# A change to a kernel

A Trainium2 kernel in raw Bass. Each change is traced through the code before it is run; then its result is given, and at the end why.

## The inputs

From the reference program:

~~~python
D_MODEL = 1024
BATCH = 1
SEQ = 256
DEPTH = 2
DEC_BATCH = 8
DEC_SEQ = 1
PAST_LEN = 1024
PAGE_SIZE = 128
N_POOL_LAYERS = (DEPTH + 1) // 2
N_NSA_LAYERS = DEPTH // 2
POOL_WINDOWS = (2, 4, 8, 16)
N_POOL_GROUPS = len(POOL_WINDOWS)
POOL_GROUP = D_MODEL // N_POOL_GROUPS
POOL_BUF = max(POOL_WINDOWS) - 1
N_HEADS = 16
HEAD_DIM = D_MODEL // N_HEADS
N_KV_HEADS = 4
GQA = N_HEADS // N_KV_HEADS
CMP_BLOCK = 32
SLC_BLOCK = 64
SLC_TOPK = 16
WINDOW = 512
Q_BLOCK = 64
N_BRANCH = 3
KV_W = N_KV_HEADS * HEAD_DIM
Q_W = N_HEADS * HEAD_DIM
NSA_IN_COLS = Q_W + 6 * KV_W + N_BRANCH * N_HEADS
FORCE_BONUS = 1000.0
D_FF = 3584
N_EXPERTS = 8
TOP_K = 2
EPS = 1e-6
NEG = -1e30
kernel_name = 'pool_nsa_hybrid_decode_step'
_drawn_inputs = setup_inputs
def setup_inputs(seed: int = 0) -> dict:
    key = jax.random.key(seed)
    k = jax.random.split(key, 24)
    f32 = jnp.float32
    n_pages = PAST_LEN // PAGE_SIZE
    n_used = DEC_BATCH * n_pages
    n_phys = n_used + n_used // 4
    win_buf = min(WINDOW, PAST_LEN)
    def nrm(kk, shape, s):
        return jax.random.normal(kk, shape, f32) * s
    page_table = jax.random.permutation(k[5], n_phys)[:n_used].astype(jnp.int32).reshape(DEC_BATCH, n_pages)
    return {
        'x_prompt': nrm(k[0], (BATCH, SEQ, D_MODEL), 1.0),
        'x_sample': nrm(k[1], (DEC_BATCH, DEC_SEQ, D_MODEL), 1.0),
        'state_pool': nrm(k[2], (N_POOL_LAYERS, DEC_BATCH, POOL_BUF, D_MODEL), 1.0),
        'cache_kv': nrm(k[3], (N_NSA_LAYERS, n_phys, PAGE_SIZE, 4, N_KV_HEADS, HEAD_DIM), 1.0),
        'state_win': nrm(k[4], (N_NSA_LAYERS, DEC_BATCH, win_buf, 2, N_KV_HEADS, HEAD_DIM), 1.0),
        'page_table': page_table,
        'norm_mix': 1.0 + nrm(k[6], (DEPTH, D_MODEL), 0.05),
        'w_pool': nrm(k[7], (N_POOL_LAYERS, N_POOL_GROUPS, POOL_GROUP, POOL_GROUP), POOL_GROUP ** -0.5),
        'pool_scale': 0.5 + nrm(k[8], (N_POOL_LAYERS, D_MODEL), 0.05),
        'w_nsa_in': nrm(k[9], (N_NSA_LAYERS, D_MODEL, NSA_IN_COLS), D_MODEL ** -0.5),
        'w_cmp_k': (1.0 + nrm(k[10], (N_NSA_LAYERS, CMP_BLOCK, N_KV_HEADS), 0.1)) / CMP_BLOCK,
        'w_cmp_v': (1.0 + nrm(k[11], (N_NSA_LAYERS, CMP_BLOCK, N_KV_HEADS), 0.1)) / CMP_BLOCK,
        'w_nsa_out': nrm(k[12], (N_NSA_LAYERS, Q_W, D_MODEL), Q_W ** -0.5),
        'norm_ffn': 1.0 + nrm(k[13], (DEPTH, D_MODEL), 0.05),
        'w_ffn_gate': nrm(k[14], (N_POOL_LAYERS, D_MODEL, D_FF), D_MODEL ** -0.5),
        'w_ffn_up': nrm(k[15], (N_POOL_LAYERS, D_MODEL, D_FF), D_MODEL ** -0.5),
        'w_ffn_down': nrm(k[16], (N_POOL_LAYERS, D_FF, D_MODEL), D_FF ** -0.5),
        'w_router': nrm(k[17], (N_NSA_LAYERS, D_MODEL, N_EXPERTS), D_MODEL ** -0.5),
        'w_moe_gate': nrm(k[18], (N_NSA_LAYERS, N_EXPERTS, D_MODEL, D_FF), D_MODEL ** -0.5),
        'w_moe_up': nrm(k[19], (N_NSA_LAYERS, N_EXPERTS, D_MODEL, D_FF), D_MODEL ** -0.5),
        'w_moe_down': nrm(k[20], (N_NSA_LAYERS, N_EXPERTS, D_FF, D_MODEL), D_FF ** -0.5),
        'norm_final': 1.0 + nrm(k[21], (D_MODEL,), 0.05),
    }
def setup_inputs(seed=0):
    import zlib
    import numpy as np
    out = dict(_drawn_inputs(seed))
    spreads = {}
    factors = {'w_cmp_k': 8.0, 'w_cmp_v': 6.163}
    for name, (base, spread) in spreads.items():
        noise = np.random.default_rng([zlib.crc32(name.encode()), seed]).standard_normal(out[name].shape)
        drawn = base * np.exp(spread * noise) if base else spread * noise
        out[name] = __import__('jax').numpy.asarray(drawn.astype(out[name].dtype))
    for name, factor in factors.items():
        out[name] = (out[name] * factor).astype(out[name].dtype)
    return out
~~~

## The kernel

This version passes the check below. Parts that the changes do not touch are left out, as marked.

~~~python
from contextlib import ExitStack
import numpy as np
import concourse.bass as bass
from concourse import mybir
F32 = mybir.dt.float32
I32 = mybir.dt.int32
ALU = mybir.AluOpType
ACT = mybir.ActivationFunctionType
AX = mybir.AxisListType.X
P = 128
D = 1024
NC = D // P
TP = 256
TS = 8
T = TP + TS
EPS = 1e-6
NEG = -1e30
POOL_WINDOWS = (2, 4, 8, 16)
POOL_BUF = 15
NH, NKV, GQA, HD = 16, 4, 4, 64
KVW = NKV * HD
QW = NH * HD
PAST = 1024
PAGE = 128
NPAGE = PAST // PAGE
CMP = 32
NCMP_P = TP // CMP
NCMP_D = PAST // CMP
SLC = 64
NSLC_D = PAST // SLC
WIN = 512
FORCE = 1000.0
SCALE = HD ** -0.5
DFF = 3584
NE = 8
FG = 512
NG = DFF // FG
FS = FG // P
NSLOT = 7
TILE = NC * FG
CAP = T // 3
NTC = 3
MAXI = NE + 8
EXPERT_TILES = 3 * NG
USES_BEFORE = 4
SLOPES = np.exp2(-8.0 * np.arange(1, NH + 1, dtype=np.float32) / NH).astype(np.float32)
# ... lines 47 to 85 left out
def const_columns():
    at, cols = 0, {}
    for name, a in constants().items():
        cols[name] = (at, a.shape[1])
        at += a.shape[1]
    return cols, at
class Steps:
    def __init__(self, eng, sem):
        self.eng, self.sem, self.n, self.per, self.it = eng, sem, 0, 0, None
    def __call__(self, ins):
        ins.then_inc(self.sem, 1)
        self.n += 1
    def settle(self):
        if self.it is None:
            self.eng.wait_ge(self.sem, self.n)
        else:
            self.eng.wait_ge(self.sem, self.it * self.per + self.n)
    def loop(self, it, per):
        self.it, self.per, self.start = it, per, self.n
    def end(self):
        assert self.n - self.start == self.per, (self.n - self.start, self.per)
        self.it = None
def bc(ap, axis, n):
    shape = list(ap.shape)
    shape.insert(axis, n)
    return ap.unsqueeze(axis).to_broadcast(shape)
def build(nc, x_prompt, x_sample, state_pool, cache_kv, state_win, page_table, norm_mix, w_pool, pool_scale,
# ... lines 113 to 117 left out
    with ctx:
        def sb(name, shape, dt=F32):
            return ctx.enter_context(nc.sbuf_tensor(name, shape, dt))
        def sem(name):
            return ctx.enter_context(nc.semaphore(name))
        mm = nc.tensor.matmul
        tr = nc.tensor.transpose
# ... lines 125 to 127 left out
        def K(name, rows=P):
            a, n = cols[name]
            return cst[0:rows, a:a + n]
        ident = K("ident")
        ones = K("ones")
        ring = sb("ring", [P, NSLOT, TILE])
        xT = sb("xT", [P, NC, T])
# ... lines 135 to 140 left out
        rms = sb("rms", [P, T])
        rstd = sb("rstd", [P, T])
        pages = sb("pages", [1, TS * NPAGE], I32)
        wn = sb("wn", [P, 2, NKV])
        wcT = sb("wcT", [NKV, 2, CMP])
        wkT = sb("wkT", [P, 2, 2, CMP])
        wb = sb("wb", [P, 2, NKV, 4])
        AR = 15800
        arena = sb("arena", [P, AR])
        banks = ctx.enter_context(nc.psum_tensor("banks", [P, 8, 512], F32))
        def carve(base, *sizes):
            out, at = [], 0
            for n in sizes:
                out.append(base[:, at:at + n])
                at += n
            assert at <= base.shape[1], (at, base.shape)
            return out
        early = ring[:, 5:7, :].rearrange("p s n -> p (s n)")
        x_nat_f, xs_nat, st_nat, wpool_f, stT_f = carve(early, 2 * D, D, D, 2 * D, NC * TS * POOL_BUF)
# ... lines 160 to 164 left out
        sq = sq_f.rearrange("p (c t) -> p c t", c=NC)
# ... lines 166 to 179 left out
        KC_, VC_, KS_, VS_, KW_, VW_ = range(6)
# ... lines 181 to 195 left out
        KT = kt_f.rearrange("p (s t) -> p s t", s=2)
# ... lines 197 to 200 left out
        PR = PR_f.rearrange("p (s r t) -> p s r t", s=4, r=2)
        PT = PT_f.rearrange("p (s t) -> p s t", s=3)
        pst = pst_f.rearrange("p (s n r) -> p s n r", s=4, n=4)
        NEG_MAX, SUM, INV_SUM, WEIGHT = range(4)
# ... lines 205 to 224 left out
        eps = sb("eps", [P, 1])
        consts_in, vecs_in, xin, xsin, states_in, wpool_in, router_in, wgates_in, wcmp_in, pages_in = (
            sem(n) for n in ("consts_in", "vecs_in", "xin", "xsin", "states_in", "wpool_in", "router_in", "wgates_in",
                             "wcmp_in", "pages_in"))
# ... lines 229 to 231 left out
        xt_ps, xt_act, xt_dve, st_ps, st_sb, vec_ps, vec_sb, wkT_ps, wkT_sb, wb_ready = (
            sem(n) for n in ("xt_ps", "xt_act", "xt_dve", "st_ps", "st_sb", "vec_ps", "vec_sb", "wkT_ps", "wkT_sb",
                             "wb_ready"))
        sq_ready, ms_ready, rms_ready, h_ready = (sem(n) for n in ("sq_ready", "ms_ready", "rms_ready", "h_ready"))
        po_ps, po_sb, pooled, mixed, pool_added = (sem(n) for n in ("po_ps", "po_sb", "pooled", "mixed", "pool_added"))
        gu_ps, silu_done, hid_done, down_ps, ffn_added = (sem(n) for n in (
            "gu_ps", "silu_done", "hid_done", "down_ps", "ffn_added"))
# ... lines 239 to 249 left out
        vcn_ps, vcn_sb, pdt_ps, pdt_sb, od_ps, od_sb, wo_ps, wo_added = (sem(n) for n in (
            "vcn_ps", "vcn_sb", "pdt_ps", "pdt_sb", "od_ps", "od_sb", "wo_ps", "wo_added"))
# ... lines 252 to 255 left out
        gt_ps, gt_sb, yn_sb, so_ps, so_added, yt_ps, yt_sb = (sem(n) for n in (
            "gt_ps", "gt_sb", "yn_sb", "so_ps", "so_added", "yt_ps", "yt_sb"))
# ... lines 258 to 263 left out
        N_PROJ = 21
        UNITS = 6 * TS
        def slot_view(s, shape):
            if shape == "up":
                return ring[:, s, :].rearrange("p (c f) -> p c f", c=NC)
            return ring[:, s, :].rearrange("p (q n) -> p q n", q=FS)
        def extra(s):
            return 16 if s in (O_TILE0 % NSLOT, (O_TILE0 + 1) % NSLOT) else 0
        def wait_tile(eng, t):
            eng.wait_ge(tile_in[t % NSLOT], 16 * (t // NSLOT + 1) + (16 if t >= O_TILE0 else 0))
        def wait_expert_tile(eng, i, j):
            s, u = j % NSLOT, j // NSLOT
            eng.wait_ge(tile_in[s], i * (16 * 3) + (16 * (USES_BEFORE + u + 1) + extra(s)))
        def ffn_tile(wg, wu, wd, j):
            g, kind = divmod(j, 3)
            if kind < 2:
                w = (wg, wu)[kind]
                return w.rearrange("(c p) f -> p c f", p=P)[:, :, g * FG:(g + 1) * FG], "up"
            return wd.rearrange("(q p) n -> p q n", p=P)[:, g * FS:(g + 1) * FS, :], "down"
        def kb_value(n):
            return sum(16 * (4 if m < 2 * TS else 9) for m in range(n % 3, n + 1, 3))
        GCOL = QW + 6 * KVW
# ... lines 286 to 288 left out
        def _(sp):
# ... lines 290 to 334 left out
            sp.wait_ge(pages_in, 16)
            def load_pages(b, half, dst, c0, c1, done):
                for n in range(4):
                    at = b * NPAGE + half * 4 + n
                    pid = sp.value_load(pages[0:1, at:at + 1], min_val=0, max_val=cache_kv.shape[1] - 1)
                    src = cache_kv[0, bass.ds(pid, 1)].rearrange("o t s k d -> (o t) (s k d)")
                    sp.dma_start(dst[:, n], src[:, c0:c1]).then_inc(done, 16)
            def expert_tile(i, j, weights):
                s = j % NSLOT
                if j >= NSLOT or not isinstance(i, int):
                    g, kind = divmod(j - NSLOT if j >= NSLOT else j + 2 * NSLOT, 3)
                    back = 0 if j >= NSLOT else NG
                    sp.wait_ge(mgu_ps if kind < 2 else mdn_ps, i * NG + (g + 1 - back))
                src, shape = ffn_tile(*weights, j)
                sp.dma_start(slot_view(s, shape), src).then_inc(tile_in[s], 16)
# ... lines 350 to 381 left out
            def dyn(w, e):
                return w[0, bass.ds(e, 1)].rearrange("o a b -> (o a) b")
# ... lines 384 to 397 left out
        def _(gp):
            for s, w in enumerate((w_cmp_k, w_cmp_v)):
                for q in range(4):
                    gp.dma_start(wn[CMP * q:CMP * (q + 1), s, :], w[0]).then_inc(wcmp_in, 16)
            with nc.allow_non_contiguous_dma(reason="256 numbers"):
                for s, w in enumerate((w_cmp_k, w_cmp_v)):
                    gp.dma_start(wcT[:, s, :], w[0].rearrange("c k -> k c")).then_inc(wcmp_in, 16)
            gp.dma_start(new_pool_sample[0, :, 0:POOL_BUF - 1], state_pool[0, :, 1:POOL_BUF]).then_inc(stored, 16)
            gp.wait_ge(po_sb, 2)
            gp.dma_start(new_pool_prompt[0, 0], pool_out[0:POOL_BUF, :]).then_inc(stored, 16)
            gp.dma_start(new_pool_sample[0, :, POOL_BUF - 1], pool_out[POOL_BUF:POOL_BUF + TS, :]).then_inc(stored, 16)
            gp.wait_ge(mixed, NC)
            gp.wait_ge(stored, 16 * 3)
            gp.memset(qz_f, 0.0).then_inc(qz_zero, 1)
            gp.memset(qa_f, 0.0).then_inc(qz_zero, 1)
            gp.memset(kcz_f, 0.0).then_inc(qz_zero, 1)
            gp.wait_ge(nat_act, 5)
            gp.wait_ge(nat_dve, 4)
            for j in range(2):
                rows = slice(j * P, (j + 1) * P)
                gp.dma_start(new_kv_prompt[0, 0, rows].rearrange("t s k d -> t (s k d)"), kvn[:, j, 0:4 * KVW]
                             ).then_inc(stored, 16)
                gp.dma_start(new_win_prompt[0, 0, rows].rearrange("t s k d -> t (s k d)"), kvn[:, j, 4 * KVW:]
                             ).then_inc(stored, 16)
            gp.dma_start(new_kv_sample[0].rearrange("b q s k d -> (b q) (s k d)"), kvs[0:TS, 0:4 * KVW]
                         ).then_inc(stored, 16)
            gp.dma_start(new_win_sample[0, :, WIN - 1].rearrange("b s k d -> b (s k d)"), kvs[0:TS, 4 * KVW:]
                         ).then_inc(stored, 16)
            gp.wait_ge(yt_sb, 6)
            gp.dma_start(y_prompt[0].rearrange("(j p) d -> p j d", p=P), yout[:, 0:2, :]).then_inc(stored, 16)
            gp.dma_start(y_sample.rearrange("b q d -> (b q) d"), yout[0:TS, 2, :]).then_inc(stored, 16)
        @block.tensor
        def _(pe):
            def norm_sums(k):
                for half in range(2):
                    pe.wait_ge(sq_ready, 2 * k + half + 1)
                    for c in range(4 * half, 4 * half + 4):
                        last = mm(banks[:, 7, 0:T], ones, sq[:, c], start=(c == 0), stop=(c == NC - 1))
                last.then_inc(ms_ready, 1)
            def h_chunk(k, c):
                pe.wait_ge(h_ready, NC * k + c + 1)
            def keep_clock(n, bank):
                for _ in range(n):
                    mm(banks[:, bank, :], ones, cst[:, 0:512], start=True, stop=True)
            pe.wait_ge(consts_in, 16)
            pe.wait_ge(xin, 16)
            pe.wait_ge(xsin, 16)
            for c in range(NC):
                for j in range(2):
                    tr(banks[:, c, j * P:(j + 1) * P], x_nat[:, j, c * P:(c + 1) * P], ident)
                tr(banks[:, c, TP:T], xs_nat[0:TS, c * P:(c + 1) * P], ident[0:TS, 0:TS]).then_inc(xt_ps, 1)
            pe.wait_ge(vecs_in, 6 * 16)
            pe.wait_ge(xt_dve, 3)
            tr(banks[:, 2, 0:48], vec_rows[:, :], ident[0:48, 0:48]).then_inc(vec_ps, 1)
            pe.wait_ge(xt_act, 4)
            norm_sums(0)
            pe.wait_ge(wcmp_in, 10 * 16)
            for a in range(2):
                last = mm(banks[:, 4, 64 * a:64 * (a + 1)], K("k_rows", NKV)[:, P * a:P * (a + 1)],
                          wcT[:, :, :].rearrange("k s c -> k (s c)"), start=True, stop=True)
            last.then_inc(wkT_ps, 1)
            n_state = TS * POOL_BUF
            pe.wait_ge(states_in, 16)
            for c in range(NC):
                last = tr(banks[:, c // 4, (c % 4) * n_state:(c % 4 + 1) * n_state],
                          st_nat[0:n_state, c * P:(c + 1) * P], ident[0:n_state, 0:n_state])
                if c % 4 == 3:
                    last.then_inc(st_ps, 1)
            pe.wait_ge(xt_dve, 4)
            for c in range(NC):
                h_chunk(0, c)
                last = tr(banks[0:POOL_BUF + TS, 5 + c // 4, (c % 4) * P:(c % 4 + 1) * P],
                          hT[:, c, TP - POOL_BUF:T], ident)
                if c % 4 == 3:
                    last.then_inc(po_ps, 1)
            pe.wait_ge(wpool_in, 4 * 16)
            pe.wait_ge(st_sb, 2)
            pe.wait_ge(vec_sb, 1)
            pe.wait_ge(wkT_sb, 1)
            pe.wait_ge(po_sb, 2)
            for g in range(4):
                pe.wait_ge(pooled, g + 1)
                for e in range(2):
                    for c in range(2):
                        last = mm(banks[:, 2 * g + e, 0:T], wpool[:, g, c, e * P:(e + 1) * P], pl[:, 2 * g + c],
                                  start=(c == 0), stop=(c == 1))
                    last.then_inc(mixed, 1)
            norm_sums(1)
            def dense_up(g):
                for s in range(FS):
                    u = FS * g + s
                    if u >= 2:
                        pe.wait_ge(hid_done, u - 1)
                    for kind in range(2):
                        t = 3 * g + kind
                        if s == 0:
                            wait_tile(pe, t)
                        w = slot_view(t % NSLOT, "up")
                        for c in range(NC):
                            if u == 0 and kind == 0:
                                h_chunk(1, c)
                            last = mm(banks[:, 2 * kind + u % 2, 0:T], w[:, c, s * P:(s + 1) * P], hT[:, c],
                                      start=(c == 0), stop=(c == NC - 1))
                    last.then_inc(gu_ps, 1)
            def dense_down(g):
                t = 3 * g + 2
                wait_tile(pe, t)
                pe.wait_ge(hid_done, FS * (g + 1))
                w = slot_view(t % NSLOT, "down")
                for d in range(NC):
                    u = NC * g + d
                    if u >= 4:
                        pe.wait_ge(ffn_added, u - 3)
                    for s in range(FS):
                        last = mm(banks[:, 4 + u % 4, 0:T], w[:, s, d * P:(d + 1) * P], hid[:, g % 2, s],
                                  start=(s == 0), stop=(s == FS - 1))
                    last.then_inc(down_ps, 1)
# ... lines 515 to 577 left out
            last.then_inc(cs_ps, 1)
            mm(banks[:, 2, 0:KVW], K("blk_of", NCMP_P), vcn_p[0:NCMP_P, :], start=True, stop=True).then_inc(rep_ps, 1)
            pe.wait_ge(qz_ready, 1)
            pe.wait_ge(wb_ready, 1)
            for r, kind in enumerate((KS_, KW_)):
                for a in range(2):
# ... lines 584 to 605 left out
            def unit_scores(n):
                b, u = divmod(n, 6)
                a, bank = (u % 2, u // 2) if u < 4 else (u - 4, 2)
                pe.wait_ge(kt_dve if n % 2 else kt_act, n // 2 + 1)
                if n == 4:
                    pe.wait_ge(vcz_ready, 2)
                mm(banks[:, bank, :], qz[:, a, b], KT[:, n % 2], start=(b == 0 and a == 0),
                   stop=(b == TS - 1 and a == 1), skip_group_check=True).then_inc(sc_done, 1)
            def compress_half(m, s):
                b, hf = divmod(m, 2)
# ... lines 616 to 627 left out
            def compressed_scores(b):
                pe.wait_ge(kc_sb, b + 1)
                for a in range(2):
                    last = mm(banks[:, 3, 32:32 + NCMP_D], qz[:, a, b], kcT[:, b % 2, a],
                              start=False, stop=(b == TS - 1 and a == 1), skip_group_check=True)
                last.then_inc(kc_used, 1)
# ... lines 634 to 649 left out
            pe.wait_ge(gates_ready, 1)
            mm(banks[:, 6, 64:112], K("spread_b", TS), gn[0:TS, 2, :], start=True, stop=True).then_inc(gd_ps, 1)
            pe.wait_ge(dec_read, 1)
            for b in range(TS):
# ... lines 654 to 658 left out
            pe.wait_ge(imp_in, 1)
            mm(banks[:, 6, 0:NSLC_D], K("same_kv"), sm16[:, 0:NSLC_D], start=True, stop=True).then_inc(imp_ps, 1)
            def where(n):
                m, r = divmod(n, 4)
                a, g = divmod(m, GQA)
                k2, i = divmod(r, 2)
                return m, a, g, k2, i, slice(HD * k2, HD * (k2 + 1))
            def prompt_scores(n):
                m, a, g, k2, i, half = where(n)
                if n >= 2:
                    pe.wait_ge(ps_in, n - 1)
                for r, kind in enumerate((KS_, KW_)):
                    last = mm(banks[:, 4 + n % 2, 256 * r:256 * r + P * (i + 1)], qT[half, a, g, i * P:(i + 1) * P],
                              zkv[half, 2 * kind + a, 0:P * (i + 1)], start=True, stop=True)
                last.then_inc(ps_ps, 1)
            def prompt_transposes(n):
                i = n % 2
                pe.wait_ge(pw_ready, n + 1)
                if n >= 2:
                    pe.wait_ge(pt_sb, n - 1)
                for r in range(2):
                    for t in range(i + 1):
                        at = (r * (i + 1) + t) * P
                        last = tr(banks[:, 2 + n % 2, at:at + P], PR[:, n % 4, r, t * P:(t + 1) * P], ident)
                last.then_inc(pt_ps, 1)
            def prompt_values(n):
# ... lines 685 to 697 left out
                last.then_inc(pv_done, 1)
            def decode_values(b, quarter):
                n = 2 * TS + b
                if quarter == 0:
# ... lines 702 to 715 left out
            def decode_outputs(b):
                pe.wait_ge(od_nat, b + 1)
                for a in range(2):
                    last = tr(banks[:, 6 + b % 2, KVW + NH * a:KVW + NH * (a + 1)], odn[0:NH, P * a:P * (a + 1)],
                              ident[0:NH, 0:NH])
                last.then_inc(odt_ps, 1)
# ... lines 722 to 752 left out
            for c in range(NC):
                if c >= 4:
                    pe.wait_ge(wo_added, c - 3)
                for m in range(8):
                    a, g = divmod(m, GQA)
# ... lines 758 to 761 left out
            norm_sums(3)
            pe.wait_ge(wo_added, 7)
            keep_clock(5, 6)
            for c in range(NC):
# ... lines 766 to 768 left out
                for c in range(NC):
                    last = mm(banks[0:CAP, 6, NE * j:NE * (j + 1)], hT[:, c, j * CAP:(j + 1) * CAP], router[:, c, :],
                              start=(c == 0), stop=(c == NC - 1))
            last.then_inc(lg_ps, 1)
            for w in range(6):
                j, hf = divmod(w, 2)
                for c in range(4):
                    last = tr(banks[0:CAP, w, c * P:(c + 1) * P], hT[:, 4 * hf + c, j * CAP:(j + 1) * CAP], ident)
                last.then_inc(xn_ps, 1)
            pe.wait_ge(rms_ready, 4)
            keep_clock(6, 7)
            pe.wait_ge(sel_ready, 1)
            for j in range(NTC):
                for q in range(j + 1):
                    mm(banks[0:CAP, 6, 32 + NE * j:32 + NE * (j + 1)],
                       K("before", CAP) if q == j else ones[0:CAP, 0:CAP], sel[0:CAP, q], start=(q == 0), stop=(q == j))
            for q in range(NTC):
                last = mm(banks[:, 6, 64:64 + NE], ones[0:CAP, :], sel[0:CAP, q], start=(q == 0), stop=(q == NTC - 1))
            last.then_inc(pos_ps, 1)
            def gather():
                for c in range(NC):
                    for j in range(NTC):
                        last = mm(banks[:, 6 + c // 4, (c % 4) * CAP:(c % 4 + 1) * CAP],
                                  xn[0:CAP, j, c * P:(c + 1) * P], Pm[0:CAP, j, :], start=(j == 0), stop=(j == NTC - 1))
                last.then_inc(xe_ps, 1)
# ... lines 794 to 800 left out
            def expert_up(i, g):
                if g == 0:
                    pe.wait_ge(xe_sb, i * 2 + 2)
                if g == 1:
                    pe.wait_ge(so_added, i * NC + NC)
                if g >= 2:
                    pe.wait_ge(mhid, i * NG + (g - 1))
                for kind in range(2):
                    wait_expert_tile(pe, i, 3 * g + kind)
# ... lines 810 to 815 left out
            def expert_down(i, g):
                wait_expert_tile(pe, i, 3 * g + 2)
                pe.wait_ge(mhid, i * NG + (g + 1))
                w = slot_view((3 * g + 2) % NSLOT, "down")
                for hf in range(2):
                    for s in range(FS):
                        last = mm(banks[0:CAP, 4 + hf, :], mh[:, g % 2, s], w[:, s, 512 * hf:512 * (hf + 1)],
                                  start=(g == 0 and s == 0), stop=(g == NG - 1 and s == FS - 1))
                last.then_inc(mdn_ps, 1)
            OUT_BANKS = (6, 7, 1, 3)
            with pe.Fori(0, count) as i:
# ... lines 827 to 840 left out
                for c in range(NC):
                    if c >= 4:
                        pe.wait_ge(so_added, i * NC + (NC + c - 3))
                    mm(banks[:, OUT_BANKS[c % 4], 0:T], ynat[0:CAP, c * P:(c + 1) * P], GT[0:CAP, :],
                       start=True, stop=True).then_inc(so_ps, 1)
            norm_sums(4)
            for c in range(NC):
                h_chunk(4, c)
            for w in range(6):
                j, hf = divmod(w, 2)
                rows = P if j < 2 else TS
                for c in range(4):
                    last = tr(banks[0:rows, w, c * P:(c + 1) * P], hT[:, 4 * hf + c, j * P:j * P + rows], ident)
                last.then_inc(yt_ps, 1)
        @block.scalar
        def _(act):
            fn = nc.scalar.activation
            def norm(k):
                for half in range(2):
                    fn(sq[:, 4 * half:4 * half + 4], xT[:, 4 * half:4 * half + 4], ACT.Square).then_inc(sq_ready, 1)
                act.wait_ge(ms_ready, k + 1)
                fn(rms[:, :], banks[:, 7, 0:T], ACT.Sqrt, bias=eps[:, 0:1], scale=1.0 / D).then_inc(rms_ready, 1)
            for c in range(1, NC, 2):
                act.wait_ge(xt_ps, c + 1)
                nc.scalar.copy(xT[:, c], banks[:, c, 0:T]).then_inc(xt_act, 1)
            act.wait_ge(xt_act, 4)
            act.wait_ge(xt_dve, 4)
            act.wait_ge(eps_ready, 1)
            norm(0)
            for hf in range(2):
                act.wait_ge(st_ps, hf + 1)
                nc.scalar.copy(stT_f[:, 480 * hf:480 * (hf + 1)], banks[:, hf, 0:480]).then_inc(st_sb, 1)
            for hf in range(2):
                act.wait_ge(po_ps, hf + 1)
                nc.scalar.copy(pool_out[0:POOL_BUF + TS, 512 * hf:512 * (hf + 1)],
                               banks[0:POOL_BUF + TS, 5 + hf, :]).then_inc(po_sb, 1)
            act.wait_ge(pool_added, NC)
            norm(1)
            for u in range(FS * NG):
                act.wait_ge(gu_ps, u + 1)
                if u >= 2:
                    act.wait_ge(hid_done, u - 1)
                fn(sg[:, u % 2], banks[:, u % 2, 0:T], ACT.Silu).then_inc(silu_done, 1)
            act.wait_ge(ffn_added, NC * NG)
            norm(2)
            for n in range(0, N_PROJ, 2):
                act.wait_ge(proj_ps, n + 1)
                if n < 12:
                    nc.scalar.copy(zkv[:, n], banks[:, n % 4, 0:T]).then_inc(proj_act, 1)
                elif n < 20:
                    nc.scalar.mul(qT[:, (n - 12) // GQA, (n - 12) % GQA], banks[:, n % 4, 0:T], SCALE).then_inc(proj_act, 1)
                else:
                    nc.scalar.copy(gz[0:48, :], banks[0:48, n % 4, 0:T]).then_inc(proj_act, 1)
            for w in range(0, 9, 2):
                act.wait_ge(nat_ps, w + 1)
                j, quad = divmod(w, 3)
                dst = kvn[:, j, 512 * quad:512 * (quad + 1)] if j < 2 else kvs[0:TS, 512 * quad:512 * (quad + 1)]
                nc.scalar.copy(dst, banks[0:(P if j < 2 else TS), 4 + w % 4, :]).then_inc(nat_act, 1)
            act.wait_ge(gates_ps, 1)
            fn(gn[:, 0:2], banks[:, 5, 0:96].rearrange("p (j n) -> p j n", j=2), ACT.Exp, scale=-1.0)
            fn(gn[0:TS, 2], banks[0:TS, 5, 96:144], ACT.Exp, scale=-1.0).then_inc(gate_e, 1)
            act.wait_ge(cs_in, 1)
            fn(pcp_f, pcp_f, ACT.Exp).then_inc(cs_exp, 1)
            for n in range(0, UNITS, 2):
                act.wait_ge(kt_ps, n + 1)
                if n >= 2:
                    act.wait_ge(sc_done, n - 1)
                nc.scalar.copy(KT[:, n % 2], banks[:, 4 + n % 2, :]).then_inc(kt_act, 1)
            act.wait_ge(pcT_ps, 1)
            nc.scalar.copy(pcT, banks[:, 7, 0:TP]).then_inc(pcT_sb, 1)
            act.wait_ge(dec_max, 1)
            fn(sc_c, sc_c, ACT.Exp, bias=sm[:, 0:1], accum_out=sm[:, 3:4]).then_inc(dec_exp, 1)
            for q in range(4):
                act.wait_ge(vcn_ps, q + 1)
# ... lines 915 to 917 left out
            fn(sc_s, sc_s, ACT.Exp, bias=sm[:, 1:2], accum_out=sm[:, 4:5])
            fn(sc_w, sc_w, ACT.Exp, bias=sm[:, 2:3], accum_out=sm[:, 5:6]).then_inc(dec_exp, 1)
            for q, dst in enumerate((PsT_f[:, 0:512], PsT_f[:, 512:1024], PwT_f)):
                act.wait_ge(pdt_ps, q + 1)
                nc.scalar.copy(dst, banks[:, q, :]).then_inc(pdt_sb, 1)
            act.wait_ge(pdt_ps, 4)
            nc.scalar.copy(PcT[0:NCMP_D, :], banks[0:NCMP_D, 3, 0:P]).then_inc(pdt_sb, 1)
            nc.scalar.copy(PnT_f[0:TS, :], banks[0:TS, 3, P:3 * P]).then_inc(pdt_sb, 1)
            for n in range(35):
                if n < 32:
# ... lines 928 to 933 left out
                if 2 <= n < 34:
# ... lines 935 to 937 left out
                    if q >= 3:
                        act.wait_ge(pv_done, q - 2)
                    nc.scalar.copy(PT[:, q % 3, 0:width], banks[:, 2 + q % 2, 0:width]).then_inc(pt_sb, 1)
                if n >= 6 and n % 4 == 2:
                    b = n // 4 - 1
                    act.wait_ge(od_ps, b + 1)
                    if b:
                        act.wait_ge(odt_ps, b)
                    nc.scalar.copy(odn[0:NH, :], banks[0:NH, 6 + b % 2, 0:KVW]).then_inc(od_nat, 1)
            act.wait_ge(wo_added, NC)
            norm(3)
            for w in range(0, 6, 2):
                act.wait_ge(xn_ps, w + 1)
                nc.scalar.copy(xn[0:CAP, w // 2, 0:512], banks[0:CAP, w, :]).then_inc(xn_act, 1)
            act.wait_ge(top_gap, 1)
            fn(one[0:CAP, 6:9], one[0:CAP, 6:9], ACT.Exp).then_inc(top_exp, 1)
            def xe_copies():
                for hf in range(2):
                    nc.scalar.copy(xe[:, 4 * hf:4 * hf + 4].rearrange("p c s -> p (c s)"),
                                   banks[:, 6 + hf, 0:4 * CAP]).then_inc(xe_sb, 1)
            act.wait_ge(table_ready, 1)
            count = act.value_load(n_items[0:1, 0:1], min_val=NE, max_val=MAXI)
            act.wait_ge(xe_ps, 1)
            xe_copies()
            with act.Fori(0, count) as i:
                for g in range(NG):
                    act.wait_ge(mgu_ps, i * NG + (g + 1))
                    if g:
                        act.wait_ge(mhid, i * NG + g)
                    fn(msg, banks[:, g % 2, 0:FS * CAP], ACT.Silu).then_inc(msilu, 1)
                act.wait_ge(mdn_ps, i * NG + NG)
                for hf in range(2):
                    nc.scalar.copy(ynat[0:CAP, 512 * hf:512 * (hf + 1)], banks[0:CAP, 4 + hf, :]).then_inc(yn_sb, 1)
                act.wait_ge(xe_ps, i + 2)
                xe_copies()
            act.wait_ge(so_added, count * NC + NC)
            norm(4)
            for w in range(0, 6, 2):
                act.wait_ge(yt_ps, w + 1)
                rows = P if w < 4 else TS
                nc.scalar.copy(yout[0:rows, w // 2, 0:512], banks[0:rows, w, :]).then_inc(yt_sb, 1)
        @block.vector
        def _(dve):
            V = nc.vector
            tt, ts, stt, red = V.tensor_tensor, V.tensor_scalar, V.scalar_tensor_tensor, V.tensor_reduce
            step = Steps(dve, dve_steps)
            def norm(k, v):
                dve.wait_ge(rms_ready, k + 1)
                step(V.reciprocal(rstd[:, :], rms[:, :]))
                step.settle()
                for c in range(NC):
                    stt(hT[:, c], xT[:, c], vecT[:, v, c:c + 1], rstd[:, :], ALU.mult, ALU.mult).then_inc(h_ready, 1)
            V.memset(eps[:, :], EPS).then_inc(eps_ready, 1)
            for c in range(0, NC, 2):
                dve.wait_ge(xt_ps, c + 1)
                V.tensor_copy(xT[:, c], banks[:, c, 0:T]).then_inc(xt_dve, 1)
            dve.wait_ge(vec_ps, 1)
            V.tensor_copy(vecT[:, :, :].rearrange("p v c -> p (v c)"), banks[:, 2, 0:48]).then_inc(vec_sb, 1)
            dve.wait_ge(vec_sb, 1)
            dve.wait_ge(xt_dve, 4)
            dve.wait_ge(xt_act, 4)
            norm(0, V_MIX0)
            dve.wait_ge(wkT_ps, 1)
            V.tensor_copy(wkT[:, :, :, :].rearrange("p a s c -> p (a s c)"), banks[:, 4, 0:128]).then_inc(wkT_sb, 1)
            tt(wb[:, :, :, :].rearrange("p s k n -> p (s k) n"),
               bc(wn[:, :, :].rearrange("p s k -> p (s k)"), 2, 4), bc(K("quarter"), 1, 8), ALU.mult).then_inc(wb_ready, 1)
            dve.wait_ge(h_ready, NC)
            dve.wait_ge(ms_ready, 1)
            h = hT[:, :, 0:TP]
            for src, dst, shift in ((h, s2, 1), (s2[:, 2:8], s4, 2), (s4[:, 2:6], s8, 4), (s8[:, 2:4], s16, 8)):
                step(tt(dst[:, :, shift:], src[:, :, shift:], src[:, :, 0:TP - shift], ALU.add))
                step(V.tensor_copy(dst[:, :, 0:shift], src[:, :, 0:shift]))
                step.settle()
            dve.wait_ge(st_sb, 2)
            for g, (s, w) in enumerate(zip((s2, s4[:, 0:2], s8[:, 0:2], s16), POOL_WINDOWS)):
                cs = slice(2 * g, 2 * g + 2)
# ... lines 1014 to 1022 left out
                stt(pl[:, cs, TP:T], ssum, 1.0 / w, hT[:, cs, TP:T], ALU.mult, ALU.subtract).then_inc(pooled, 1)
                dve.wait_ge(pooled, g + 1)
            for c in range(NC):
                dve.wait_ge(mixed, c + 1)
                stt(xT[:, c], banks[:, c, 0:T], vecT[:, V_POOL, c:c + 1], xT[:, c], ALU.mult, ALU.add
                    ).then_inc(pool_added, 1)
            dve.wait_ge(pool_added, NC)
            dve.wait_ge(po_ps, 2)
            norm(1, V_FFN0)
            def dense_adds(g):
                for d in range(NC):
                    u = NC * g + d
                    dve.wait_ge(down_ps, u + 1)
                    if g:
                        dve.wait_ge(ffn_added, u - NC + 1)
                    tt(xT[:, d], banks[:, 4 + u % 4, 0:T], xT[:, d], ALU.add).then_inc(ffn_added, 1)
            for g in range(NG + 1):
                if g < NG:
                    for s in range(FS):
# ... lines 1042 to 1046 left out
                if g:
                    dense_adds(g - 1)
            dve.wait_ge(ffn_added, NC * NG)
            norm(2, V_MIX1)
            def order_queries(q):
                wait_tile(dve, Q_TILE0 + q)
                src = slot_view(Q_SLOT0 + q, "up").rearrange("p c (k g d) -> p c k g d", k=2, g=GQA)
                dst = wq[q].rearrange("p (c g k d) -> p c g k d", c=NC, g=GQA, k=2)
                if q:
                    dve.wait_ge(wq_ready, 2)
                for k2 in range(2):
                    V.tensor_copy(dst[:, :, :, k2, :], src[:, :, k2]).then_inc(wq_ready, 1)
# ... lines 1059 to 1122 left out
            step.settle()
            tt(pc3, pc3, bc(spread[:, 0:32], 2, NCMP_P), ALU.subtract).then_inc(cs_in, 1)
            def repeat_values():
                dve.wait_ge(rep_ps, 1)
                for a in range(2):
                    src = bc(banks[:, 2, P * a:P * (a + 1)].rearrange("p (k d) -> p k d", k=2), 1, GQA)
                    mask = bc(K("head_of")[:, 8 * a:8 * (a + 1)].rearrange("p (g k) -> p g k", g=GQA), 3, HD)
                    tt(vcz[:, 4 * a:4 * (a + 1)].rearrange("p g (k d) -> p g k d", k=2), src, mask, ALU.mult
                       ).then_inc(vcz_ready, 1)
            def compressed_weights():
# ... lines 1133 to 1144 left out
                step.settle()
                tt(pc3, pc3, bc(spread[:, 0:32], 2, NCMP_P), ALU.mult).then_inc(cs_w, 1)
            for n in range(1, UNITS, 2):
                dve.wait_ge(kt_ps, n + 1)
# ... lines 1149 to 1183 left out
            dve.wait_ge(dec_read, 1)
            red(sm[:, 0:1], sc_c, AX, ALU.max, negate=True).then_inc(dec_max, 1)
            dve.wait_ge(gd_ps, 1)
            step(tt(gd, banks[:, 6, 64:112].rearrange("p (r h) -> p r h", r=3), bc(K("is_head"), 1, 3), ALU.mult))
# ... lines 1188 to 1211 left out
            step(red(sm[:, 1:2], sc_s, AX, ALU.max, negate=True))
            red(sm[:, 2:3], sc_w, AX, ALU.max, negate=True).then_inc(dec_max, 1)
            dve.wait_ge(dec_exp, 2)
            step(V.reciprocal(sm[:, 9:11], sm[:, 4:6]))
# ... lines 1216 to 1224 left out
            def head(n):
                m, r = divmod(n, 4)
                a, g = divmod(m, GQA)
                k2, i = divmod(r, 2)
                return (2 * a + k2) * GQA + g, i
            def prompt_max(n):
                hd, i = head(n)
                width = P * (i + 1)
                dve.wait_ge(ps_ps, n + 1)
                if n >= 4:
                    dve.wait_ge(pt_ps, n - 3)
                stt(PR[:, n % 4, :, 0:width], bc(K("dist_p")[:, TP - width:TP], 1, 2), float(SLOPES[hd]),
                    banks[:, 4 + n % 2, :].rearrange("p (r t) -> p r t", r=2)[:, :, 0:width], ALU.mult, ALU.add
                    ).then_inc(ps_in, 1)
                dve.wait_ge(ps_in, n + 1)
                red(pst[:, n % 4, NEG_MAX], PR[:, n % 4, :, 0:width], AX, ALU.max, negate=True).then_inc(ps_max, 1)
            def prompt_weights(n):
                hd, i = head(n)
                width = P * (i + 1)
                o = n % 4
                dve.wait_ge(ps_exp, n + 1)
                step(V.reciprocal(pst[:, o, INV_SUM], pst[:, o, SUM]))
                step.settle()
                step(tt(pst[:, o, WEIGHT], pst[:, o, INV_SUM],
                        gn[:, i, NH:3 * NH].rearrange("p (r h) -> p r h", r=2)[:, :, hd], ALU.mult))
                step.settle()
                tt(PR[:, o, :, 0:width], PR[:, o, :, 0:width], bc(pst[:, o, WEIGHT], 2, width), ALU.mult
                   ).then_inc(pw_ready, 1)
# ... lines 1253 to 1270 left out
            for c in range(NC):
                dve.wait_ge(wo_ps, c + 1)
                tt(xT[:, c], banks[:, 4 + c % 4, 0:T], xT[:, c], ALU.add).then_inc(wo_added, 1)
            dve.wait_ge(wo_added, NC)
            norm(3, V_FFN1)
            for w in range(1, 6, 2):
                dve.wait_ge(xn_ps, w + 1)
                V.tensor_copy(xn[0:CAP, w // 2, 512:1024], banks[0:CAP, w, :]).then_inc(xn_dve, 1)
            R = slice(0, CAP)
# ... lines 1280 to 1341 left out
            def code_of(i):
                return dve.value_load(items[0:1, i:i + 1] if isinstance(i, int) else items[0:1, bass.ds(i, 1)],
                                      min_val=0, max_val=3 * NE - 1)
            def places(code):
                for j in range(NTC):
                    last = ts(Pm[R, j], K("iota_s", CAP), posc[R, j, bass.ds(code, 1)], None, ALU.is_equal)
                last.then_inc(P_ready, 1)
# ... lines 1349 to 1375 left out
INPUTS = ["x_prompt", "x_sample", "state_pool", "cache_kv", "state_win", "page_table", "norm_mix", "w_pool",
          "pool_scale", "w_nsa_in", "w_cmp_k", "w_cmp_v", "w_nsa_out", "norm_ffn", "w_ffn_gate", "w_ffn_up",
          "w_ffn_down", "w_router", "w_moe_gate", "w_moe_up", "w_moe_down", "norm_final"]
OUTPUTS = [(1, TP, D), (TS, 1, D), (1, 1, POOL_BUF, D), (1, TS, POOL_BUF, D), (1, 1, TP, 4, NKV, HD),
           (1, TS, 1, 4, NKV, HD), (1, 1, TP, 2, NKV, HD), (1, TS, WIN, 2, NKV, HD)]
def kernel(**inputs):
# ... lines 1382 to 1385 left out
    for name in INPUTS:
        a = np.ascontiguousarray(inputs[name])
        arrays["in_" + name] = a
        args.append(nc.dram_tensor("in_" + name, a.shape, mybir.dt.from_np(a.dtype), kind="ExternalInput").ap())
    table = np.concatenate(list(constants().values()), axis=1)
    arrays["in_consts"] = table
    args.append(nc.dram_tensor("in_consts", table.shape, F32, kind="ExternalInput").ap())
    for i, shape in enumerate(OUTPUTS):
        args.append(nc.dram_tensor(f"out_{i}", shape, F32, kind="ExternalOutput").ap())
# ... lines 1395 to 1398 left out
~~~

## The check

Each version is built for the chip and then run in the instruction-level simulator with its race detector on. The run must end, and the outputs must be finite and agree with the reference within bounds. A version can fail by a data race, a semaphore race, a deadlock, NaN or inf, wrong values, a read of memory that it has not written, or a refusal by the build. The simulator fills memory that was never written with NaN and refuses most reads of bytes that still belong to an earlier tile.

## Change 1, to the kernel above

~~~diff
--- before.py
+++ after.py
@@ -429,10 +429,9 @@
         @block.tensor
         def _(pe):
             def norm_sums(k):
-                for half in range(2):
-                    pe.wait_ge(sq_ready, 2 * k + half + 1)
-                    for c in range(4 * half, 4 * half + 4):
-                        last = mm(banks[:, 7, 0:T], ones, sq[:, c], start=(c == 0), stop=(c == NC - 1))
+                for c in range(NC):
+                    pe.wait_ge(sq_ready, NC * k + c + 1)
+                    last = mm(banks[:, 7, 0:T], ones, sq[:, c], start=(c == 0), stop=(c == NC - 1))
                 last.then_inc(ms_ready, 1)
             def h_chunk(k, c):
                 pe.wait_ge(h_ready, NC * k + c + 1)
@@ -451,11 +450,6 @@
             tr(banks[:, 2, 0:48], vec_rows[:, :], ident[0:48, 0:48]).then_inc(vec_ps, 1)
             pe.wait_ge(xt_act, 4)
             norm_sums(0)
-            pe.wait_ge(wcmp_in, 10 * 16)
-            for a in range(2):
-                last = mm(banks[:, 4, 64 * a:64 * (a + 1)], K("k_rows", NKV)[:, P * a:P * (a + 1)],
-                          wcT[:, :, :].rearrange("k s c -> k (s c)"), start=True, stop=True)
-            last.then_inc(wkT_ps, 1)
             n_state = TS * POOL_BUF
             pe.wait_ge(states_in, 16)
             for c in range(NC):
@@ -473,7 +467,7 @@
             pe.wait_ge(wpool_in, 4 * 16)
             pe.wait_ge(st_sb, 2)
             pe.wait_ge(vec_sb, 1)
-            pe.wait_ge(wkT_sb, 1)
+            pe.wait_ge(xt_dve, 3)
             pe.wait_ge(po_sb, 2)
             for g in range(4):
                 pe.wait_ge(pooled, g + 1)
@@ -483,6 +477,12 @@
                                   start=(c == 0), stop=(c == 1))
                     last.then_inc(mixed, 1)
             norm_sums(1)
+            pe.wait_ge(wcmp_in, 10 * 16)
+            pe.wait_ge(pool_added, 5)
+            for a in range(2):
+                last = mm(banks[:, 4, 64 * a:64 * (a + 1)], K("k_rows", NKV)[:, P * a:P * (a + 1)],
+                          wcT[:, :, :].rearrange("k s c -> k (s c)"), start=True, stop=True)
+            last.then_inc(wkT_ps, 1)
             def dense_up(g):
                 for s in range(FS):
                     u = FS * g + s
@@ -500,6 +500,8 @@
                                       start=(c == 0), stop=(c == NC - 1))
                     last.then_inc(gu_ps, 1)
             def dense_down(g):
+                if g == 0:
+                    pe.wait_ge(wkT_sb, 1)
                 t = 3 * g + 2
                 wait_tile(pe, t)
                 pe.wait_ge(hid_done, FS * (g + 1))
@@ -855,16 +857,18 @@
         @block.scalar
         def _(act):
             fn = nc.scalar.activation
-            def norm(k):
-                for half in range(2):
-                    fn(sq[:, 4 * half:4 * half + 4], xT[:, 4 * half:4 * half + 4], ACT.Square).then_inc(sq_ready, 1)
+            def norm(k, added=None, base=0):
+                for c in range(NC):
+                    if added is None:
+                        act.wait_ge(xt_act if c % 2 else xt_dve, c // 2 + 1)
+                    else:
+                        act.wait_ge(added, base + (c + 1))
+                    fn(sq[:, c], xT[:, c], ACT.Square).then_inc(sq_ready, 1)
                 act.wait_ge(ms_ready, k + 1)
                 fn(rms[:, :], banks[:, 7, 0:T], ACT.Sqrt, bias=eps[:, 0:1], scale=1.0 / D).then_inc(rms_ready, 1)
             for c in range(1, NC, 2):
                 act.wait_ge(xt_ps, c + 1)
                 nc.scalar.copy(xT[:, c], banks[:, c, 0:T]).then_inc(xt_act, 1)
-            act.wait_ge(xt_act, 4)
-            act.wait_ge(xt_dve, 4)
             act.wait_ge(eps_ready, 1)
             norm(0)
             for hf in range(2):
@@ -874,15 +878,13 @@
                 act.wait_ge(po_ps, hf + 1)
                 nc.scalar.copy(pool_out[0:POOL_BUF + TS, 512 * hf:512 * (hf + 1)],
                                banks[0:POOL_BUF + TS, 5 + hf, :]).then_inc(po_sb, 1)
-            act.wait_ge(pool_added, NC)
-            norm(1)
+            norm(1, pool_added)
             for u in range(FS * NG):
                 act.wait_ge(gu_ps, u + 1)
                 if u >= 2:
                     act.wait_ge(hid_done, u - 1)
                 fn(sg[:, u % 2], banks[:, u % 2, 0:T], ACT.Silu).then_inc(silu_done, 1)
-            act.wait_ge(ffn_added, NC * NG)
-            norm(2)
+            norm(2, ffn_added, NC * (NG - 1))
             for n in range(0, N_PROJ, 2):
                 act.wait_ge(proj_ps, n + 1)
                 if n < 12:
@@ -944,8 +946,7 @@
                     if b:
                         act.wait_ge(odt_ps, b)
                     nc.scalar.copy(odn[0:NH, :], banks[0:NH, 6 + b % 2, 0:KVW]).then_inc(od_nat, 1)
-            act.wait_ge(wo_added, NC)
-            norm(3)
+            norm(3, wo_added)
             for w in range(0, 6, 2):
                 act.wait_ge(xn_ps, w + 1)
                 nc.scalar.copy(xn[0:CAP, w // 2, 0:512], banks[0:CAP, w, :]).then_inc(xn_act, 1)
@@ -970,8 +971,7 @@
                     nc.scalar.copy(ynat[0:CAP, 512 * hf:512 * (hf + 1)], banks[0:CAP, 4 + hf, :]).then_inc(yn_sb, 1)
                 act.wait_ge(xe_ps, i + 2)
                 xe_copies()
-            act.wait_ge(so_added, count * NC + NC)
-            norm(4)
+            norm(4, so_added, count * NC)
             for w in range(0, 6, 2):
                 act.wait_ge(yt_ps, w + 1)
                 rows = P if w < 4 else TS
@@ -997,10 +997,6 @@
             dve.wait_ge(xt_dve, 4)
             dve.wait_ge(xt_act, 4)
             norm(0, V_MIX0)
-            dve.wait_ge(wkT_ps, 1)
-            V.tensor_copy(wkT[:, :, :, :].rearrange("p a s c -> p (a s c)"), banks[:, 4, 0:128]).then_inc(wkT_sb, 1)
-            tt(wb[:, :, :, :].rearrange("p s k n -> p (s k) n"),
-               bc(wn[:, :, :].rearrange("p s k -> p (s k)"), 2, 4), bc(K("quarter"), 1, 8), ALU.mult).then_inc(wb_ready, 1)
             dve.wait_ge(h_ready, NC)
             dve.wait_ge(ms_ready, 1)
             h = hT[:, :, 0:TP]
@@ -1029,6 +1025,10 @@
             dve.wait_ge(pool_added, NC)
             dve.wait_ge(po_ps, 2)
             norm(1, V_FFN0)
+            dve.wait_ge(wkT_ps, 1)
+            V.tensor_copy(wkT[:, :, :, :].rearrange("p a s c -> p (a s c)"), banks[:, 4, 0:128]).then_inc(wkT_sb, 1)
+            tt(wb[:, :, :, :].rearrange("p s k n -> p (s k) n"),
+               bc(wn[:, :, :].rearrange("p s k -> p (s k)"), 2, 4), bc(K("quarter"), 1, 8), ALU.mult).then_inc(wb_ready, 1)
             def dense_adds(g):
                 for d in range(NC):
                     u = NC * g + d
~~~

### Trace

1. Hunks in order.
 - `norm_sums`: eight waits `sq_ready, NC * k + c + 1`, one per matmul; target is bank 7, columns 0:264.
 - PE after `norm_sums(0)`: the `wcmp_in` wait and the two `wkT` matmuls into bank 4 are removed.
 - PE before the mixing loop: `wkT_sb, 1` becomes `xt_dve, 3`.
 - PE after `norm_sums(1)`: `wcmp_in, 160`, `pool_added, 5`, then the `wkT` matmuls into bank 4.
 - `dense_down`: `wkT_sb, 1` when g is 0.
 - ACT `norm`: eight Squares, each behind its own wait; the two waits before `norm(0)` go.
 - ACT calls: `norm(1, pool_added)`, `norm(2, ffn_added, 48)`, `norm(3, wo_added)`, `norm(4, so_added, count * NC)`; the full-count waits before them go.
 - DVE: the `wkT` copy and the `wb` product move from after `norm(0)` to after `norm(1)`.

2. Counts of `sq_ready`. Each norm now gives 8 increments. k=0 waits 1..8, k=1 waits 9..16, k=4 waits 33..40. ACT is the only printed incrementer and makes 8 per call, so the totals match. `ms_ready` still rises once per norm, and `act.wait_ge(ms_ready, k + 1)` matches it.

3. `norm(0)` on ACT. For c=0 the wait is `xt_dve >= 1`, which is the copy of chunk 0. For c=1 it is `xt_act >= 1`, chunk 1. For c=7 it is `xt_act >= 4`, chunk 7. Each Square reads a chunk whose copy is counted. In bank 7, PE's first sum could meet ACT's copy of chunk 7, but PE passes `pe.wait_ge(xt_act, 4)` before `norm_sums(0)`. That closes it.

4. Removed wait before mixing. Mixing writes bank 2g+e. Bank 4 last held transposed x chunk 4, copied by DVE as its third copy, so `xt_dve, 3` covers it; PE has also passed `xt_dve, 4`. Banks 0 and 1 have `st_sb, 2`, bank 2 has `vec_sb, 1`, banks 5 and 6 have `po_sb, 2`. Bank 3 was copied under `xt_act` 2. Bank 7 was read by the ACT Sqrt; `pooled, 1` comes from DVE after `norm(0, V_MIX0)`, which waited on `rms_ready, 1`. All eight banks are free for mixing.

5. Moved `wkT` matmuls. Bank 4 now holds mixed chunk 4. DVE reads it in the fifth add, and `pe.wait_ge(pool_added, 5)` covers exactly that one. The next bank 4 writer is `dense_down` at u=0, behind `wkT_sb, 1`, which the DVE copy increments. `dense_up` writes banks 0 to 3 only.

6. Could the move form a cycle? DVE waits on `wkT_ps` after `norm(1)`. That norm needs `rms_ready, 2`, from ACT after `ms_ready, 2`, from PE's `norm_sums(1)`, which stands before the `wkT` matmuls. These need `pool_added, 5`, which DVE gave earlier. PE's `dense_down(0)` needs `wkT_sb`, which DVE gives before its dense loop. No cycle. The `wn` read in the `wb` product is ordered by `wkT_ps`, since PE waited for `wcmp_in, 160` first. The printed consumer `pe.wait_ge(wb_ready, 1)` stands far later.

7. `norm(1)`: is the destination bank of the sum free? Before the change ACT squared nothing until `pool_added >= 8`, so `sq_ready` for k=1 implied that all eight mixed banks had been read. That wait is gone; the first Square waits for `pool_added >= 1` only.

8. Running it by hand. Mixing at g=3, e=1 writes `banks[:, 2 * g + e, 0:T]`, bank 7, giving `mixed` = 8. PE then enters `norm_sums(1)`. DVE runs its loop: c=0 reads bank 0 and raises `pool_added` to 1; it then continues with banks 1, 2 and so on up to bank 7 at c=7. Meanwhile ACT passes `pool_added >= 1`, squares chunk 0, and `sq_ready` becomes 9. PE passes `sq_ready >= 9` and issues `mm(banks[:, 7, 0:T], ones, sq[:, 0], start=True)`.

9. Does any line hold that matmul behind the DVE read of bank 7? PE's waits between the last mixing matmul and this one are `sq_ready, 9` alone; `pool_added, 5` stands after `norm_sums(1)` and would not reach 8 anyway. The matmuls for c=1..6 imply at most `pool_added` 7. Only the c=7 matmul, behind `sq_ready, 16`, implies the eighth add. So seven matmuls write bank 7, columns 0:264, on all 128 partitions, with nothing ordering them after DVE's `stt(xT[:, c], banks[:, c, 0:T], ...)` at c=7. DVE's `mixed, 8` orders only the earlier producer before that read. Both touch the same bytes. The Trainium skill's PSUM page also says that a TensorE write and a VectorE read in one bank and quadrant at once raise a collision; engines are ordered by semaphores only. The finding is an unordered write against a read, and the mixed values of chunk 7 may also be replaced by partial sums.

10. Is the overlap likely, too? After chunk 0's add, DVE has seven more to run, while the path to the first overwrite is one Square of 264 columns and one matmul. All mixed chunks can be ready early because DVE finishes `pooled` before the adds. The overwrite can easily precede the read.

11. `norm(3)` has the same shape. `tt(xT[:, c], banks[:, 4 + c % 4, 0:T], ...)` at c=7 reads bank 7; `norm_sums(3)` starts on `sq_ready, 25`, implying `wo_added >= 1`. PE itself waited for `wo_added` 4 at c=7, and the `wo_added, 7` wait stands after the sums. The eighth read is not covered.

12. `norm(2)`: u=55 uses bank 4+3=7, and the first sum's own `sq_ready` wait implies only `ffn_added >= 49`. The place of `norm_sums(2)` lies in left-out lines, so only the exposure is recorded.

13. `norm(4)`: `OUT_BANKS[5 % 4]` is bank 7. The last PE wait before the sums is `so_added` at count*NC-based 8-chunk offset plus 4 for c=7 of the last trip, and the first sum needs one increment past `count * NC`. The sixth add's read of bank 7 has no printed wait ahead of the first sum. The DVE side of that loop is left out.

14. Where `sq` lies relative to `pl`, `hid` and the others is left out, so overlap in SBUF is not judged. The new ACT operands are fp32 SBUF slices with the same partitions; they are legal. The register expression `base + (c + 1)` has the form used elsewhere.

15. Weighing: counts, bank 4 and the moved DVE block hold. The first fault is in `norm_sums(1)`: bank 7 is written after `sq_ready, 9` while DVE's eighth pool add still has to read it. It is met before the dense phase and is unordered on every schedule, so the race detector should report it ahead of any value comparison. The forecast is a data race on PSUM bank 7.

Verdict before the run: it fails with a data race (chance of passing: 3 in 100).

### Result

The version failed with a data race.

~~~text
PsumBankConflict: PSUM bank conflict (core 0): DVE READ(banks) and the earlier PE WRITE(banks) both use PSUM bank 7, partitions 0-31, and nothing orders them: the earlier instruction is PE instruction #66 and engine DVE is only synchronized with PE instructions through #65.
Prior Instruction I-2525 :  PE Matmult wait:S[sq_ready]>=9 out=[dt.float32@banks_set+3584:[[4096, 128], [1, 264]]] in=[dt.float32@arena_set:[[15800, 128], [1, 264]], dt.float32@cst_set+128:[[2805, 128], [1, 128]]] start_tensor_calc=True stop_tensor_calc=False tile_size=(128, 128) tile_position=(0, 0) 
Current Instruction I-6493 : DVE TensorScalarPtr wait:S[mixed]>=8 out=[dt.float32@xT_set+1848:[[2112, 128], [1, 264]]] in=[dt.float32@banks_set+3584:[[4096, 128], [1, 264]], dt.float32@vecT_set+47:[[48, 128], [1, 1]], dt.float32@xT_set+1848:[[2112, 128], [1, 264]]] op0=AluOpType.mult reverse0=False op1=AluOpType.add reverse1=False apply_transpose=False is_tensor_scalar_addr=False is_scalar_tensor_tensor=True is_tensor_tensor_scan=False negate_second_output=False  update:S[pool_added]++1
~~~

## Trying a fix

Step 9 found it: PE #66 is the first sum of norm_sums(1), a write of bank 7 behind sq_ready >= 9, against the DVE add behind mixed >= 8. Steps 11 to 13 expose norms 3, 2, 4. Each needs its last bank 7 read ordered before its first sum.

~~~diff
--- before.py
+++ after.py
@@ -430,4 +430,7 @@
         def _(pe):
             def norm_sums(k):
+                if k:
+                    free, n = ((pool_added, NC), (ffn_added, NC * NG), (wo_added, NC), (sq_ready, NC * k + 6))[k - 1]
+                    pe.wait_ge(free, n)
                 for c in range(NC):
                     pe.wait_ge(sq_ready, NC * k + c + 1)
~~~

Counts 8, 56 and 8 name the last bank 7 adds. For norm 4, sq_ready 38 follows so_added count * NC + 6, the sixth output's add. The eight Squares stay separate and early. The old full-count waits already implied these events, so a cycle is unlikely. The main risk is arena overlap: early Squares of norms 2, 3 or 4 may overwrite bytes still being read, such as hid, through left-out carving. Chance of passing: 66 in 100.

The patched version passed the check.

The pass confirms that the added waits close the pair, and that the early Squares met no arena race; the patched version was not run on a chip. The patch cures the fault. It gives up overlap: the first sums of norms 1 to 3 await the last add, those of norm 4 six Squares. A PE wait on `so_added` at `count * NC + 6` would be more direct. "the sixth output's add" leans on left-out DVE lines; norms 2 to 4 were not tested alone.

## Why change 1 failed

The deciding rule is that different engines' accesses to one PSUM bank and quadrant must be ordered. It comes from the message and the Trainium skill's PSUM page, which gives wrong reads and `PSUM_COLLISION` for an overlap. Before the change, `act.wait_ge(pool_added, NC)` placed all eight reads ahead of the sum. A chip can be harmed, also by a matmul that overwrites chunk 7 before the read (not run).

The trace in hindsight. The forecast was right, and steps 7 to 9 decided it. Step 11 recounts too: `sq_ready` 25 implies `wo_added >= 1`, PE's own wait gives 4, and bank 7's last read is add 8. The failing run stopped before it; the patched version waits there for `wo_added` 8. Steps 12 and 13 leaned on left-out lines. Their bank arithmetic holds (u=55 and c=5 use bank 7), and the patched version waits for `ffn_added` 56 and `sq_ready` 38. Step 14 left the SBUF layout open. The patched version keeps the separate Squares behind their own waits, and its pass shows no SBUF race from them.

To carry over. When a full-count wait is split into per-chunk waits, check what else it guarded: an accumulator's PSUM bank must have had its last reader before the first chunk's matmul, not only before the last.
